# A change to a kernel

A Trainium2 kernel in raw Bass. Each change is traced through the code before it is run; then its result is given, and at the end why.

## The inputs

From the reference program:

~~~python
D_MODEL = 1024
BATCH = 1
SEQ = 512
DEPTH = 1
DEC_BATCH = 8
DEC_SEQ = 8
PAST_LEN = 4096
PAGE_SIZE = 128
GLA_HEADS = 4
GLA_DK = (D_MODEL // 2) // GLA_HEADS
GLA_DV = D_MODEL // GLA_HEADS
GLA_GATE_RANK = 16
GLA_TAU = 16.0
HGRN_EXPAND = 128
HGRN_HEADS = D_MODEL // HGRN_EXPAND
HGRN_DV = D_MODEL // HGRN_HEADS
LB_FLOOR = 1e-20
D_FF = ((8 * D_MODEL // 3 + 255) // 256) * 256
CHUNK = 64
EPS = 1e-6
SPLIT_SIZES = (
    GLA_HEADS * GLA_DK,
    GLA_HEADS * GLA_DK,
    GLA_HEADS * GLA_DV,
    GLA_HEADS * GLA_DV,
    GLA_GATE_RANK,
    HGRN_HEADS * HGRN_EXPAND,
    HGRN_HEADS * HGRN_EXPAND,
    HGRN_HEADS * HGRN_DV,
    HGRN_HEADS * HGRN_DV,
    D_MODEL,
    D_MODEL,
)
D_IN = sum(SPLIT_SIZES)
kernel_name = "gla_hgrn2_parallel_decoder_step"
_drawn_inputs = setup_inputs
def setup_inputs(seed: int = 0) -> dict:
    key = jax.random.key(seed)
    ks = jax.random.split(key, 16)
    f32 = jnp.float32
    nrm = lambda k, s, sc: jax.random.normal(k, s, f32) * sc
    gain = lambda k, s: 1.0 + 0.05 * jax.random.normal(k, s, f32)
    return {
        "x_prompt": nrm(ks[0], (BATCH, SEQ, D_MODEL), 1.0),
        "x_sample": nrm(ks[1], (DEC_BATCH, DEC_SEQ, D_MODEL), 1.0),
        "state_gla": nrm(ks[2], (DEPTH, DEC_BATCH, GLA_HEADS, GLA_DK, GLA_DV), 0.5),
        "state_hgrn": nrm(ks[3], (DEPTH, DEC_BATCH, HGRN_HEADS, HGRN_EXPAND, HGRN_DV), 0.5),
        "norm_mix_pre": gain(ks[4], (DEPTH, D_MODEL)),
        "norm_mix_post": gain(ks[5], (DEPTH, D_MODEL)),
        "norm_ffn_pre": gain(ks[6], (DEPTH, D_MODEL)),
        "norm_ffn_post": gain(ks[7], (DEPTH, D_MODEL)),
        "w_in": nrm(ks[8], (DEPTH, D_MODEL, D_IN), D_MODEL ** -0.5),
        "gla_w_lr2": nrm(ks[9], (DEPTH, GLA_GATE_RANK, GLA_HEADS * GLA_DK), GLA_GATE_RANK ** -0.5),
        "gla_b_lr": nrm(ks[10], (DEPTH, GLA_HEADS * GLA_DK), 0.1),
        "gla_onorm": gain(ks[11], (DEPTH, GLA_DV)),
        "hgrn_lb": nrm(ks[12], (DEPTH, HGRN_HEADS * HGRN_EXPAND), 0.5),
        "hgrn_onorm": gain(ks[13], (DEPTH, HGRN_DV)),
        "w_out": nrm(ks[14], (DEPTH, D_MODEL, D_MODEL), D_MODEL ** -0.5),
        "w_ffn_in": nrm(jax.random.fold_in(ks[15], 0), (DEPTH, D_MODEL, 2 * D_FF), D_MODEL ** -0.5),
        "w_ffn_out": nrm(jax.random.fold_in(ks[15], 1), (DEPTH, D_FF, D_MODEL), D_FF ** -0.5),
    }
def setup_inputs(seed=0):
    import zlib
    import numpy as np
    out = dict(_drawn_inputs(seed))
    spreads = {}
    factors = {}
    for name, (base, spread) in spreads.items():
        noise = np.random.default_rng([zlib.crc32(name.encode()), seed]).standard_normal(out[name].shape)
        drawn = base * np.exp(spread * noise) if base else spread * noise
        out[name] = __import__('jax').numpy.asarray(drawn.astype(out[name].dtype))
    for name, factor in factors.items():
        out[name] = (out[name] * factor).astype(out[name].dtype)
    return out
~~~

## The kernel

This version passes the check below. Parts that the changes do not touch are left out, as marked.

~~~python
from contextlib import ExitStack
import concourse.bass as bass
import concourse.mybir as mybir
ALU = mybir.AluOpType
ACT = mybir.ActivationFunctionType
F32 = mybir.dt.float32
F32R = mybir.dt.float32r
I32 = mybir.dt.int32
P = 128
D = 1024
KT = D // P
TP, NB, SL = 512, 8, 8
TS = NB * SL
T = TP + TS
HT = T // 2
C = 128
NC = TP // C
NT = NC + 1
GH, HH = 4, 8
GR, DVG = 16, 256
FF = 2816
FT = FF // P
EPS = 1e-6
TAU = 16.0
LEVELS = (1, 2, 4, 8, 16, 32, 64)
NL = len(LEVELS)
G = GH
ENDS = [0]
for _w in (512, 512, 1024, 1024, GR, 1024, 1024, 1024, 1024, 1024, 1024):
    ENDS.append(ENDS[-1] + _w)
GQ, GK, GV, GG, GLR, HQ, HF, HI, HG, GA, GB = ENDS[:-1]
UNITS = [(HF, 256, 0), (HF, 256, 1), (GK, 128, 0), (GQ, 128, 0), (HQ, 256, 0), (HQ, 256, 1),
         (GV, 256, 0), (GV, 256, 1), (HI, 256, 0), (HI, 256, 1),
         (GA, 256, 0), (GG, 256, 0), (GA, 256, 1), (GG, 256, 1),
         (GB, 256, 0), (HG, 256, 0), (GB, 256, 1), (HG, 256, 1)]
NU = len(UNITS)
GATE0 = 10
# ... lines 38 to 44 stand in the diff
         16: ["o0", "o1", "ss0", "o2"], 17: ["ss1", "o3", "ss2", "norm0", "norm1", "norm2", "ss3"]}
STEPS = [s for n in range(NU) for s in AFTER.get(n, [])]
NR = len(STEPS)
STEP = {name: r for r, name in enumerate(STEPS)}
assert NR % 2 == 0
def build(nc, x_prompt, x_sample, state_gla, state_hgrn, norm_mix_pre, norm_mix_post, norm_ffn_pre,
          norm_ffn_post, w_in, gla_w_lr2, gla_b_lr, gla_onorm, hgrn_lb, hgrn_onorm, w_out, w_ffn_in,
          w_ffn_out, y_prompt, y_sample, gla_prompt, gla_sample, hgrn_prompt, hgrn_sample):
    keep = ExitStack()
    def sb(name, shape, dt=F32, on=None):
        return (on or keep).enter_context(nc.sbuf_tensor(name, shape, dt))
    def sem(name):
        return keep.enter_context(nc.semaphore(name))
    x_hi = sb("x_hi", [P, KT, T], F32R)
    x_lo = sb("x_lo", [P, KT, T], F32R)
    w_raw_t = sb("w_raw_t", [P, NRAW, KT, P])
    w_hi_t = sb("w_hi_t", [P, NSPL, KT, P], F32R)
    w_lo_t = sb("w_lo_t", [P, NSPL, KT, P], F32R)
    ident = sb("ident", [P, P])
    eps_c = sb("eps_c", [P, 1])
    one_c = sb("one_c", [P, 1])
    gain = sb("gain", [P, 2, KT])
    stat = sb("stat", [P, 2, NT])
    h_t = sb("h_t", [P, NT, D])
    ps = keep.enter_context(nc.psum_tensor("ps", [P, 8, 512], F32))
    def proj(u):
        return ps[:, 2 * (u % 2):2 * (u % 2) + 2, 0:HT]
    def slot(r):
        return ps[:, 4 + 2 * (r % 2):6 + 2 * (r % 2), :].rearrange("p a b -> p (a b)")
    def halves(ap):
        return ap.rearrange("p (a b) -> p a b", a=2)
    w_raw = [sem(f"w_raw{i}") for i in range(NRAW)]
    w_hi = sem("w_hi")
    w_lo = sem("w_lo")
    unit_done = sem("unit_done")
    unit_free = sem("unit_free")
# ... lines 81 to 85 left out
    x_in = [sem(f"x_in{c}") for c in range(NT)]
# ... lines 87 to 111 left out
    o_sq = sem("o_sq")
    rst = sem("rst")
    merged_s = sem("merged_s")
    m_hi = sem("m_hi")
    v2 = lambda w: w.rearrange("o (k p) n -> p (o k) n", p=P)
    win_v, wout_v, wf1_v, wf2_v = v2(w_in), v2(w_out), v2(w_ffn_in), v2(w_ffn_out)
    xp_v = x_prompt.rearrange("o (c p) d -> c p (o d)", p=P)
    xs_v = x_sample.rearrange("b t d -> (b t) d")
    yp_v = y_prompt.rearrange("o (c p) d -> c p (o d)", p=P)
    ys_v = y_sample.rearrange("b t d -> (b t) d")
    tok = lambda c: P if c < NC else TS
    gla_v = lambda t: t.rearrange("o b h k v -> k (o b h) v").rearrange("k (b h) v -> k h b v", h=GH)
    hgrn_v = lambda t: t.rearrange("o b h k v -> k (o b h) v").rearrange("k (b h) v -> k h b v", h=HH)
    head = lambda t, i: t[:, bass.ds(i, 1), :, :].rearrange("k o b v -> k (o b) v")
    def held(eng, scratch, s, value):
        eng.wait_ge(s, value)
# ... lines 128 to 133 stand in the diff
        nc.scalar.activation(w_hi_t[:, u % NSPL, 0:nk, :], w_raw_t[:, u % NRAW, 0:nk, :],
                             ACT.Copy).then_inc(w_hi, 1)
    def split_lo(u, nk=KT):
        nc.vector.tensor_tensor(w_lo_t[:, u % NSPL, 0:nk, :], w_raw_t[:, u % NRAW, 0:nk, :],
                                w_hi_t[:, u % NSPL, 0:nk, :].bitcast(F32), ALU.subtract).then_inc(w_lo, 1)
    def unit_passes(u, out, hi, lo, nk=KT, first=True, last=True, ready=None):
        todo = [(w, x, k) for k in range(nk) for w, x in ((w_lo_t, hi), (w_hi_t, lo), (w_hi_t, hi))]
        for i, (w, x, k) in enumerate(todo):
            if ready is not None and i % 3 == 0:
                ready(k)
            for q in range(2):
                m = nc.tensor.matmul(out[:, q, :], w[:, u % NSPL, k, :], x(k, q),
                                     start=first and i == 0, stop=last and i == len(todo) - 1)
        return m
    xh = lambda k, q: x_hi[:, k, q * HT:(q + 1) * HT]
    xl = lambda k, q: x_lo[:, k, q * HT:(q + 1) * HT]
    merged_stack = ExitStack()
    merged = sb("merged", [P, KT, T], F32, merged_stack)
    sa = ExitStack()
    A = lambda name, shape, dt=F32: sb(name, shape, dt, sa)
    Z = A("Z", [P, 3, T])
    L4 = A("L4", [P, 4, T])
    T3 = A("T3", [P, 3, T])
    B = A("B", [P, 3, T])
    Q = A("Q", [P, 3, T])
    K = A("K", [P, 3, T])
    Am = A("Am", [P, NC * 3, C])
    As = A("As", [TS, 3, TS])
    v_t = A("v_t", [P, NT, 4 * P])
    k_t = A("k_t", [P, NT, 3 * P])
    sp_t = A("sp_t", [P, NC, 4 * P])
    ssg = h_t[:, 0:2, :].rearrange("p a (b v) -> p (a b) v", v=DVG)
    ssh = h_t[:, 2:4, :].rearrange("p a (b h v) -> p (a b) h v", h=2, v=P)
    Gt = A("Gt", [P, 4, T])
    E2 = A("E2", [P, 2, T])
    glr = A("glr", [GR, T])
# ... lines 170 to 175 left out
    rowm = A("rowm", [TS, NB])
# ... lines 177 to 181 left out
    dec = A("dec", [P, 3, NC + NB])
    k_flat = k_t[:, :, :].rearrange("p a b -> p (a b)")
    kblk = [t[:, :, :].rearrange("p a b -> p (a b)")[0:TS, 0:NB * P].rearrange("p (b d) -> p b d", b=NB)
            for t in (T3, B, T3)]
    over, at = {1: Z[:, :, :]}, 0
    for L in (2, 4, 8, 16, 32, 64, 128):
        blocks = (T if L <= SL else TP) // L
        over[L] = B[:, :, :].rearrange("p a b -> p (a b)")[:, at:at + 3 * blocks].rearrange("p (h n) -> p h n", h=3)
        at += 3 * blocks
    assert at <= 3 * T
    xt = [h_t[:, c, :] for c in range(NT)]
    square = v_t[:, :, :].rearrange("p a b -> p (a b)")[:, 0:D]
# ... lines 194 to 198 left out
    with block:
        @block.sync
        def _(sp):
            for c in range(NT):
                sp.dma_start(xt[c][0:tok(c), :], xp_v[c] if c < NC else xs_v).then_inc(x_in[c], 16)
# ... lines 204 to 207 left out
            with nc.sync.Fori(0, G) as j:
                j18 = sp.snap(j * NU)
                for n, (col, width, t) in enumerate(UNITS):
                    first = (j * (width // P) + (col // P + t)) * P + col % P
                    sp.wait_ge(w_lo, j18 + (n + 1))
                    load_unit(sp, n + 1, win_v[:, :, bass.ds(first, P)])
            for u in range(UB, UB + 2):
                sp.wait_ge(w_lo, u)
                load_unit(sp, u, wout_v[:, :, (u - UB) * P:(u - UB + 1) * P])
            sp.wait_ge(w_lo, UB + 2)
        @block.gpsimd
        def _(pool):
# ... lines 220 to 224 left out
            for t in (ident, ones, mask, rowm, pool_w):
                ins = nc.gpsimd.memset(t[:], 0.0 if t is ident else 1.0)
                ins.then_inc(consts, 1)
# ... lines 228 to 249 left out
            pool.wait_ge(turned, KT)
# ... lines 251 to 254 left out
            def store_states(j, heads=2):
                hold(sp_s, j * 2 + 2)
                pool.dma_start(gla_prompt.rearrange("o b h k v -> k (o b h) v")[:, bass.ds(j, 1), :],
                               sp_t[:, NC - 1:NC, 0:DVG]).then_inc(st_out, 16)
                pool.dma_start(hgrn_prompt.rearrange("o b h k v -> k (o b h) v")[:, bass.ds(2 * j, 2), :],
                               sp_t[:, NC - 1, DVG:2 * DVG].rearrange("k (h v) -> k h v", h=2)).then_inc(st_out, 16)
# ... lines 261 to 272 left out
        def _(act):
            scratch = act.alloc_register("act_scratch")
# ... lines 275 to 283 left out
            act.activation(stat[:, 1, :], stat[:, 1, :], ACT.Exp, scale=-0.5).then_inc(squared, 1)
            for u in range(2):
                act.wait_ge(w_raw[u % NRAW], loaded(u))
                split_hi(u)
            for k in range(KT):
# ... lines 289 to 291 left out
                act.activation(x_hi[:, k, :], turn_slot(ps, k)[:, 0:T], ACT.Copy, scale=gain[:, 0, k:k + 1]).then_inc(x_hi_s, 1)
            act.wait_ge(w_raw[2 % NRAW], loaded(2))
            split_hi(2)
            act.wait_ge(lb_d, 1)
            act.activation(lb[:, 1, :], lb[:, 1, :], ACT.Exp).then_inc(lb_a, 1)
            act.wait_ge(lb_d, 2)
            act.activation(lb[:, 5, :], lb[:, 5, :], ACT.Ln, scale=-1.0, bias=one_c[:, :]).then_inc(lb_a, 1)
            act.wait_ge(unit_done, 1)
            act.activation(halves(glr[:, :]), proj(0)[0:GR], ACT.Copy).then_inc(unit_free, 1)
            with nc.scalar.Fori(0, G) as j:
# ... lines 302 to 306 left out
                def freed(ins, name):
                    ins.then_inc(step_free[STEP[name] % 2], 1)
                def evacuate(n):
                    hold(unit_done, j18 + (n + 2))
                    src = proj(n + 1)
                    if n < 2:
                        if n == 0:
                            hold(merged_s, j + 1)
                        act.activation(halves(Z[:, 1 + n, :]), src, ACT.Copy).then_inc(unit_free, 1)
                    elif n == 2:
                        act.activation(halves(K[:, 0, :]), src, ACT.Copy).then_inc(unit_free, 1)
                    elif n < 6:
                        act.activation(halves(Q[:, n - 3, :]), src, ACT.Copy,
                                       scale=float(P) ** -0.5 if n == 3 else 1.0).then_inc(unit_free, 1)
                    elif n < GATE0:
                        act.activation(halves(Gt[:, n - 6, :]), src, ACT.Copy).then_inc(unit_free, 1)
                    elif n % 2 == 0:
                        hold(gate_s, j * 4 + ((n - GATE0) // 2 + 1))
                        act.activation(halves(E2[:, 0, :]), src, ACT.Sigmoid).then_inc(unit_free, 1)
                    else:
                        act.activation(halves(E2[:, 1, :]), src, ACT.Sigmoid)
                        act.activation(halves(Gt[:, (n - GATE0) // 2, :]), src, ACT.Copy).then_inc(unit_free, 1)
                def spread(h):
                    for b in range(NB):
                        ins = act.activation(kblk[h][:, b, :], k_t[0:TS, NC, h * P:(h + 1) * P], ACT.Copy, scale=rowm[:, b:b + 1])
                    ins.then_inc(kblk_s, 1)
# ... lines 333 to 337 left out
                def turn_v(d):
# ... lines 339 to 341 left out
                    ins = act.activation(v_t[0:TS, NC, d * P:(d + 1) * P], s[0:TS, TP:TP + P], ACT.Copy)
                    freed(ins, f"v{d}")
                act.preload_act_table_set("natural_log_exp_and_others")
                for n in range(NU):
# ... lines 346 to 352 left out
                    if n == 2:
# ... lines 354 to 362 left out
                        act.activation(T3[:, :, :], T3[:, :, :], ACT.Ln, bias=one_c[:, :]).then_inc(z_abs, 1)
# ... lines 364 to 398 left out
                for h in range(3):
                    step(f"norm{h}")
                    freed(act.activation(Z[:, h, :], slot(STEP[f"norm{h}"])[:, 0:T], ACT.Ln,
                                         scale=1.0 / (DVG if h == 0 else P), bias=eps_c[:, :]), f"norm{h}")
                    act.drain()
                    act.activation(Z[:, h, :], Z[:, h, :], ACT.Exp, scale=-0.5).then_inc(rst, 1)
            act.wait_ge(unit_done, UB)
            act.wait_ge(merged_s, G)
            for k in range(KT - 2):
                act.activation(x_hi[:, k, :], merged[:, k, :], ACT.Copy).then_inc(m_hi, 1)
        @block.vector
        def _(dve):
            dve.memset(eps_c[:, :], EPS)
            dve.memset(one_c[:, :], 1.0)
            dve.memset(stat[:, :, :], 1.0).then_inc(setup, 1)
            dve.drain().then_inc(w_lo, 1)
            dve.drain().then_inc(unit_free, 1)
# ... lines 416 to 420 left out
            for c in range(NT):
                dve.tensor_scalar(xt[c][0:tok(c), :], xt[c][0:tok(c), :], stat[0:tok(c), 1, c:c + 1], None, ALU.mult).then_inc(scaled, 1)
            dve.wait_ge(small, 16 * 6)
            for k in range(KT):
                dve.wait_ge(x_hi_s, k + 1)
                dve.scalar_tensor_tensor(x_lo[:, k, :], turn_slot(ps, k)[:, 0:T], gain[:, 0, k:k + 1],
                                         x_hi[:, k, :].bitcast(F32), ALU.mult, ALU.subtract).then_inc(x_lo_s, 1)
                if k in (KT - 4, KT - 1):
                    u = (KT - 4, KT - 1).index(k)
                    dve.wait_ge(w_hi, u + 1)
                    split_lo(u)
            dve.wait_ge(w_hi, 3)
            split_lo(2)
            dve.tensor_tensor(lb[:, 1, :], gain[:, 1, :], gain[:, 1, :], ALU.subtract).then_inc(lb_d, 1)
# ... lines 435 to 446 left out
            with nc.vector.Fori(0, G) as j:
# ... lines 448 to 451 left out
                def freed(ins, name):
                    ins.then_inc(step_free[STEP[name] % 2], 1)
# ... lines 454 to 457 left out
                def block_decays():
# ... lines 459 to 464 left out
                    dve.tensor_copy(dec[:, :, NC:NC + NB], over[SL][:, :, TP // SL:T // SL]).then_inc(dec_s, 1)
                def level_next(i):
# ... lines 467 to 469 left out
                    if 2 * L > SL:
# ... lines 471 to 474 left out
                        first, behind = two[:, :, :, 0:1], two[:, :, :, 1:2]
                    else:
# ... lines 477 to 479 left out
                        first, behind = two[:, :, 0:1], two[:, :, 1:2]
                    dve.tensor_tensor(qf, qf, first.broadcast_to(shape), ALU.mult)
                    ins = dve.tensor_tensor(kf, kf, behind.broadcast_to(shape), ALU.mult)
                    ins.then_inc(lvl if i < NL - 1 else qs, 1)
                def level_take(i):
# ... lines 485 to 491 left out
                    ins = dve.copy_predicated(
# ... lines 493 to 495 left out
                    if L <= 4:
                        n = TS // 2 // L
                        o = 3 * NC * C // 2
                        ins = dve.copy_predicated(
# ... lines 500 to 503 left out
                def diagonal(i):
                    step(f"diag{i}")
                    s = slot(STEP[f"diag{i}"])
                    if i < 2:
                        ins = dve.tensor_tensor(Am[:, 6 * i:6 * i + 6, :], s[:, 0:6 * C].rearrange("p (h t) -> p h t", t=C),
                                                ident[:, :].rearrange("p (o t) -> p o t", o=1).broadcast_to([P, 6, C]), ALU.mult)
                    else:
                        ins = dve.tensor_tensor(As[:, :, :], s[0:TS, 0:3 * TS].rearrange("p (h t) -> p h t", t=TS),
                                                ident[0:TS, 0:TS].rearrange("p (o t) -> p o t", o=1).broadcast_to([TS, 3, TS]), ALU.mult)
                    freed(ins, f"diag{i}")
                def gate(t):
# ... lines 515 to 517 left out
                    dve.scalar_tensor_tensor(Gt[:, t, :], Gt[:, t, :], onm[:, min(t, 2):min(t, 2) + 1], E2[:, 0, :],
                                             ALU.mult, ALU.mult).then_inc(gate_s, 1)
                dve.tensor_copy(wlr[:, :], wlr4[:, bass.ds(j * P, P)]).then_inc(lbj_s, 1)
                dve.tensor_copy(blr[:, :], blr4[:, bass.ds(j, 1)]).then_inc(lbj_s, 1)
                for a, b in ((0, 5), (1, 4)):
                    dve.tensor_copy(lbj[:, a, :], lb[:, b, bass.ds(2 * j, 2)]).then_inc(lbj_s, 1)
                dve.drain()
                for n in range(NU):
                    if 8 <= n < 8 + NL:
                        level_next(n - 8)
                    dve.wait_ge(w_hi, j18 + (n + 4))
                    split_lo(n + 3)
                    if n == 3:
# ... lines 531 to 533 left out
                        dve.tensor_tensor(K[:, 1:3, :], L4[:, 1:3, :], Z[:, 1:3, :], ALU.subtract).then_inc(l_dve, 1)
# ... lines 535 to 540 left out
                    if n == 7:
# ... lines 542 to 544 left out
                        dve.tensor_tensor(Q[:, :, :], Q[:, :, :], Z[:, :, :], ALU.mult).then_inc(lvl, 1)
# ... lines 546 to 551 left out
                    if n == 16:
                        dve.wait_ge(st_in, j * 48 + 48)
                        dve.memset(tick[:, :], 0.0)
                        for i in range(2):
# ... lines 556 to 558 left out
                            for c in (2 * i, 2 * i + 1):
                                dS = s[:, (c % 2) * 4 * P:(c % 2 + 1) * 4 * P]
                                if c == 0:
                                    ins = dve.tensor_copy(sp_t[:, 0, :], dS)
                                else:
                                    if c != 2:
                                        dve.drain()
                                    for h, (a, b) in enumerate(((0, 256), (256, 384), (384, 512))):
                                        ins = dve.scalar_tensor_tensor(sp_t[:, c, a:b], sp_t[:, c - 1, a:b], dec[:, h, c:c + 1],
# ... lines 568 to 570 left out
                def sample_states(i):
# ... lines 572 to 574 left out
                    for b in (range(4 * i, 4 * i + 4) if i < 2 else range(NB)):
                        st = ssg[:, b, :] if h == 0 else ssh[:, b, h - 1, :]
                        ins = dve.scalar_tensor_tensor(st, st, dec[:, h, NC + b:NC + b + 1],
# ... lines 578 to 593 left out
                dve.tensor_tensor(merged[:, bass.ds(2 * j, 2), :], L4[:, 0:2, :], L4[:, 2:4, :], ALU.add).then_inc(merged_s, 1)
                sample_states(3)
        @block.tensor
        def _(pe):
# ... lines 598 to 607 left out
            pe.wait_ge(w_lo, 2)
            pe.wait_ge(x_lo_s, KT - 3)
            unit_passes(0, proj(0), xh, xl, ready=lambda k: pe.wait_ge(x_lo_s, k + 1)).then_inc(unit_done, 1)
            with nc.tensor.Fori(0, G) as j:
# ... lines 612 to 615 left out
                def do_step(name):
# ... lines 617 to 666 left out
                    elif name[0] == "o":
                        d = int(name[1:])
                        h = head_of[d]
                        cols = slice(d * P, (d + 1) * P)
# ... lines 671 to 700 left out
                for n in range(NU):
                    pe.wait_ge(unit_free, j18 + (n + 1))
                    pe.wait_ge(w_lo, j18 + (n + 3))
                    unit_passes(n + 1, proj(n + 1), xh, xl).then_inc(unit_done, 1)
# ... lines 705 to 728 left out
    with nc.Block() as block:
        @block.sync
        def _(sp):
            sp.dma_start(head(hgrn_v(hgrn_sample), HH - 1), last_head).then_inc(st_last, 16)
            for u in range(UB + 2, UC + 2):
                sp.wait_ge(w_lo, u)
                src = wout_v[:, :, (u - UB) * P:(u - UB + 1) * P] if u < UC else wf1_v[:, :, (u - UC) * FF:(u - UC) * FF + P]
                load_unit(sp, u, src)
                if u == UB + 4:
                    sp.wait_ge(st_out, 80 * G - 16)
                    sp.wait_ge(st_last, 16)
                    for c in range(NT):
                        sp.dma_start(h_t[0:tok(c), c, :], xp_v[c] if c < NC else xs_v).then_inc(h_in, 16)
                    sp.dma_start(g_post[:, :], norm_mix_post.partition_broadcast(P).rearrange("p o d -> p (o d)")).then_inc(h_in, 16)
                    sp.dma_start(g_pre[:, :], norm_ffn_pre.partition_broadcast(P).rearrange("p o d -> p (o d)")).then_inc(h_in, 16)
        @block.scalar
        def _(act):
            for k in range(KT - 2, KT):
                act.activation(x_hi[:, k, :], merged[:, k, :], ACT.Copy).then_inc(m_hi, 1)
            for u in range(UB, UC):
                act.wait_ge(w_raw[(u + 2) % NRAW], loaded(u + 2))
                act.wait_ge(unit_done, u)
                split_hi(u + 2)
                act.wait_ge(unit_done, u + 1)
                act.activation(halves(mt[:, u - UB, :]), proj(u), ACT.Copy).then_inc(unit_free, 1)
            def rms(c, src, done):
                n = tok(c)
                act.activation(msq[0:n, :], src, ACT.Square, accum_out=stat[0:n, 0, c:c + 1])
                act.drain()
                act.activation(stat[0:n, 1, c:c + 1], stat[0:n, 0, c:c + 1], ACT.Ln, scale=1.0 / D, bias=eps_c[0:n, :])
                act.drain()
                act.activation(stat[0:n, 1, c:c + 1], stat[0:n, 1, c:c + 1], ACT.Exp, scale=-0.5).then_inc(done, 1)
            for i in range(NT + 2):
                if i < NT:
                    act.wait_ge(m_tok, i + 1)
                    rms(i, tok_slot(ps, i)[0:tok(i), :], m_rms)
                if 1 <= i <= NT:
                    act.wait_ge(h_s, i)
                    rms(i - 1, h_t[0:tok(i - 1), i - 1, :], h_rms)
                if i >= 2:
                    c = i - 2
                    act.wait_ge(h_turn, c + 1)
                    act.activation(x_hi[:, :, c * P:c * P + tok(c)], turned_tile(c), ACT.Copy).then_inc(f_hi, 1)
        @block.vector
        def _(dve):
            for k in range(KT):
                dve.wait_ge(m_hi, k + 1)
                dve.tensor_tensor(x_lo[:, k, :], merged[:, k, :], x_hi[:, k, :].bitcast(F32), ALU.subtract).then_inc(m_lo, 1)
            for u in range(UB, UC):
                dve.wait_ge(w_hi, u + 3)
                split_lo(u + 2)
            dve.wait_ge(h_in, 16 * (NT + 2))
            for i in range(NT + 2):
                if i < NT:
                    n, half = tok(i), hn[0:tok(i), i % 3, :]
# ... lines 784 to 786 left out
                    dve.scalar_tensor_tensor(half, tok_slot(ps, i)[0:n, :], stat[0:n, 1, i:i + 1], g_post[0:n, :],
                                             ALU.mult, ALU.mult).then_inc(m_half, 1)
                    dve.drain()
                    dve.tensor_tensor(h_t[0:n, i, :], h_t[0:n, i, :], half, ALU.add).then_inc(h_s, 1)
                if 1 <= i <= NT:
                    c = i - 1
                    n = tok(c)
                    dve.wait_ge(h_rms, c + 1)
                    dve.scalar_tensor_tensor(hn[0:n, c % 3, :], h_t[0:n, c, :], stat[0:n, 1, c:c + 1], g_pre[0:n, :],
                                             ALU.mult, ALU.mult).then_inc(hn_s, 1)
                if i >= 2:
                    c = i - 2
                    dve.wait_ge(f_hi, c + 1)
                    cols = slice(c * P, c * P + tok(c))
                    dve.tensor_tensor(x_lo[:, :, cols], turned_tile(c), x_hi[:, :, cols].bitcast(F32), ALU.subtract).then_inc(f_lo, 1)
        @block.tensor
        def _(pe):
            for u in range(UB, UC):
                pe.wait_ge(unit_free, u)
                pe.wait_ge(w_lo, u + 2)
                unit_passes(u, proj(u), xh, xl,
                            ready=(lambda k: pe.wait_ge(m_lo, k + 1)) if u == UB else None).then_inc(unit_done, 1)
            def turn_m(c):
                if c >= 4:
                    pe.wait_ge(f_lo, c - 3)
                for k in range(KT):
                    m = nc.tensor.transpose(tok_slot(ps, c)[0:tok(c), k * P:(k + 1) * P], mt[:, k, c * P:c * P + tok(c)], ident[:, :])
                m.then_inc(m_tok, 1)
            pe.wait_ge(unit_free, UC + 1)
            for c in range(4):
                turn_m(c)
            for c in range(NT):
                n = tok(c)
                if c == 2:
                    turn_m(4)
                pe.wait_ge(m_half, c + 1)
                pe.wait_ge(hn_s, c + 1)
                for k in range(KT):
                    m = nc.tensor.transpose(tok_slot(ps, c)[:, k * P:k * P + n], hn[0:n, c % 3, k * P:(k + 1) * P], ident[0:n, 0:n])
# ... lines 826 to 837 stand in the diff
    LOOPS = (FT - 1) // PAIRS
# ... lines 839 to 845 stand in the diff
                    first = sp.snap(i * (PAIRS * P) + ((n // 2 + 1) * P + n % 2 * FF))
                    sp.wait_ge(w_lo, i6 + (UC + 2 + n))
# ... lines 848 to 854 stand in the diff
            act.reg_mov(scratch, 0)
            def pair(i6, i3, p):
                for n in (2 * p, 2 * p + 1):
                    held(act, scratch, w_raw[(UC + n + 2) % NRAW], loaded(UC + n + 2, i3))
                    held(act, scratch, unit_done, i6 + (UC + n))
                    split_hi(UC + n + 2, KT)
                    held(act, scratch, unit_done, i6 + (UC + n + 1))
                    if n % 2 == 0:
                        held(act, scratch, ff_l, i3 + (p + 1))
                        act.activation(halves(fe[:, 0, :]), proj(UC + n), ACT.Sigmoid)
                        act.activation(halves(fa[:, 0, :]), proj(UC + n), ACT.Copy).then_inc(unit_free, 1)
                        act.drain().then_inc(ff_a, 1)
            with nc.scalar.Fori(0, LOOPS) as i:
                i6 = act.snap(i * 2 * PAIRS)
                i3 = act.snap(i * PAIRS)
                act.preload_act_table_set("sigmoid_and_others")
                for p in range(PAIRS):
                    pair(i6, i3, p)
            pair(2 * PAIRS * LOOPS, PAIRS * LOOPS, 0)
        @block.vector
        def _(dve):
            dve.memset(fe[:, :, 0:1], 0.0).then_inc(ff_l, 1)
            def pair(i6, i3, p, row):
                for n in (2 * p, 2 * p + 1):
                    dve.wait_ge(w_hi, i6 + (UC + n + 3))
                    split_lo(UC + n + 2)
                dve.wait_ge(ff_a, i3 + (p + 1))
                dve.tensor_tensor(fa[:, 0, :], fa[:, 0, :], fe[:, 0, :], ALU.mult)
                dve.drain()
                dve.wait_ge(unit_done, i6 + (UC + 2 * p + 2))
                dve.tensor_tensor(halves(fe[:, 0, :]), halves(fa[:, 0, :]), proj(UC + 2 * p + 1), ALU.mult).then_inc(unit_free, 1)
# ... lines 886 to 892 stand in the diff
                for p in range(PAIRS):
                    pair(i6, i3, p, bass.ds(i * PAIRS + p, 1))
            pair(2 * PAIRS * LOOPS, PAIRS * LOOPS, 0, slice(FT - 1, FT))
        @block.tensor
        def _(pe):
            def pair(i6, p):
                for n in (2 * p, 2 * p + 1):
                    pe.wait_ge(unit_free, i6 + (UC + n))
                    pe.wait_ge(w_lo, i6 + (UC + n + 2))
                    unit_passes(UC + n, proj(UC + n), xh, xl).then_inc(unit_done, 1)
            with nc.tensor.Fori(0, LOOPS) as i:
                i6 = pe.snap(i * 2 * PAIRS)
                for p in range(PAIRS):
# ... lines 906 to 1061 stand in the diff
def turn_slot(ps, k):
    return ps[:, 2 * (k % 4):2 * (k % 4) + 2, :].rearrange("p a b -> p (a b)")
def tok_slot(ps, c):
    return ps[:, 2 * (c % 4):2 * (c % 4) + 2, :].rearrange("p a b -> p (a b)")
_INS = ["x_prompt", "x_sample", "state_gla", "state_hgrn", "norm_mix_pre", "norm_mix_post", "norm_ffn_pre",
        "norm_ffn_post", "w_in", "gla_w_lr2", "gla_b_lr", "gla_onorm", "hgrn_lb", "hgrn_onorm", "w_out",
        "w_ffn_in", "w_ffn_out"]
_BY_FEATURE = ("norm_mix_pre", "gla_b_lr", "gla_onorm", "hgrn_lb", "hgrn_onorm")
_OUTS = [((1, 512, 1024), "float32"), ((8, 8, 1024), "float32"), ((1, 1, 4, 128, 256), "float32"),
         ((1, 8, 4, 128, 256), "float32"), ((1, 1, 8, 128, 128), "float32"), ((1, 8, 8, 128, 128), "float32")]
def kernel(**inputs):
    import numpy as _np
    import concourse.bacc as _bacc
    from concourse import mybir as _mybir
    from concourse.bass_utils import run_bass_kernel_spmd as _run
    nc = _bacc.Bacc("TRN2", target_bir_lowering=False, num_devices=1)
    arrays, args = {}, []
    for name in _INS:
        a = inputs[name]
        if name in _BY_FEATURE:
            a = _np.asarray(a).reshape(-1, 128).T
# ... lines 1083 to 1085 left out
    for i, (shape, dtype) in enumerate(_OUTS):
# ... lines 1087 to 1091 left out
~~~

## The check

Each version is built for the chip and then run in the instruction-level simulator with its race detector on. The run must end, and the outputs must be finite and agree with the reference within bounds. A version can fail by a data race, a semaphore race, a deadlock, NaN or inf, wrong values, a read of memory that it has not written, or a refusal by the build. The simulator fills memory that was never written with NaN and refuses most reads of bytes that still belong to an earlier tile.

## Change 1, to the kernel above

~~~diff
--- before.py
+++ after.py
@@ -38,7 +38,11 @@
 UB = 1 + G * NU
 UC = UB + D // P
 UD = UC + 2 * FT
-KCUT = ((0, 8), (8, 8), (16, 6))
+HALF = D // 2
+KPAIRS = FT // 2
+ND = 2 * KPAIRS
+ORDER = (NC, 0, 1, 2, 3)
+F_BANK = {(0, 4): 4, (0, 0): 5, (0, 1): 6, (0, 2): 7, (0, 3): 2, (1, 4): 3, (1, 0): 0, (1, 1): 1, (1, 2): 4, (1, 3): 5}
 NRAW, NSPL = 2, 3
 AFTER = {1: ["decay"], 6: ["diag0", "diag1", "diag2"], 7: ["level0", "v0"], 8: ["level1", "v1"], 9: ["level2", "v2"],
          10: ["level3", "v3"], 11: ["level4"], 12: ["level5"], 13: ["level6"], 14: ["kt0", "kt1"], 15: ["ds0", "ds1"],
@@ -128,6 +132,12 @@
         eng.reg_alu(scratch, scratch, 1, ALU.add)
     def load_unit(eng, u, src, nk=KT):
         eng.dma_start(w_raw_t[:, u % NRAW, 0:nk, :], src).then_inc(w_raw[u % NRAW], 16)
+    def rows(t):
+        return t.rearrange("p k n -> p (k n)").rearrange("p (a n) -> p a n", a=2)
+    def load_rows(eng, n):
+        u, (half, kp) = UD + n, divmod(n, KPAIRS)
+        eng.dma_start(rows(w_raw_t[:, u % NRAW, :, :]),
+                      wf2_v[:, 2 * kp:2 * kp + 2, half * HALF:(half + 1) * HALF]).then_inc(w_raw[u % NRAW], 16)
     def loaded(u, more=0):
         return more * 16 + 16 * (u // NRAW + 1)
     def split_hi(u, nk=KT):
@@ -826,12 +836,11 @@
                 m.then_inc(h_turn, 1)
     sbk.close()
     merged_stack.close()
-    act_hi = sb("act_hi", [P, FT, T], F32R)
-    act_lo = sb("act_lo", [P, FT, T], F32R)
+    act_t = sb("act_t", [P, FT, 2 * T], F32R)
+    act_hi, act_lo_s, act_lo = act_t[:, :, 0:T], act_t[:, :, T:T + TS], act_t[:, :, T + TS:2 * T]
     sc = ExitStack()
     fe = sb("fe", [P, 2, T], F32, sc)
     fa = sb("fa", [P, 2, T], F32, sc)
-    hs_out = sem("hs_out")
     ff_a = sem("ff_a")
     ff_l = sem("ff_l")
     PAIRS = 3
@@ -839,7 +848,6 @@
     with nc.Block() as block:
         @block.sync
         def _(sp):
-            sp.dma_start(ys_v, h_t[0:TS, NC, :]).then_inc(hs_out, 16)
             with nc.sync.Fori(0, LOOPS) as i:
                 i6 = sp.snap(i * 2 * PAIRS)
                 for n in range(2 * PAIRS):
@@ -848,7 +856,7 @@
                     load_unit(sp, UC + 2 + n, wf1_v[:, :, bass.ds(first, P)])
             for n in range(2):
                 sp.wait_ge(w_lo, UD + n)
-                load_unit(sp, UD + n, wf2_v[:, KCUT[n][0]:KCUT[n][0] + KCUT[n][1], 0:P], KCUT[n][1])
+                load_rows(sp, n)
         @block.scalar
         def _(act):
             scratch = act.alloc_register("act_scratch_c")
@@ -886,7 +894,8 @@
                 dve.drain()
                 dve.tensor_copy(act_hi[:, row, :], fe[:, 0:1, :])
                 dve.drain()
-                dve.tensor_tensor(act_lo[:, row, :], fe[:, 0:1, :], act_hi[:, row, :].bitcast(F32), ALU.subtract).then_inc(ff_l, 1)
+                dve.tensor_tensor(act_lo[:, row, :], fe[:, 0:1, 0:TP], act_hi[:, row, 0:TP].bitcast(F32), ALU.subtract)
+                dve.tensor_tensor(act_lo_s[:, row, :], fe[:, 0:1, TP:T], act_hi[:, row, TP:T].bitcast(F32), ALU.subtract).then_inc(ff_l, 1)
             with nc.vector.Fori(0, LOOPS) as i:
                 i6 = dve.snap(i * 2 * PAIRS)
                 i3 = dve.snap(i * PAIRS)
@@ -906,156 +915,155 @@
                     pair(i6, p)
             pair(2 * PAIRS * LOOPS, 0)
     sc.close()
-    part = sb("part", [P, KT, NT])
-    junk = x_lo[:, 0:NT, 0:P]
-    f_t = sb("f_t", [P, T])
-    f_main = sb("f_main", [P, NC, D])
-    f_tok = [f_main[:, c, :] for c in range(NC)] + [h_t[:, NC, :]]
-    h_back = w_raw_t[:, 0, :, :].rearrange("p k n -> p (k n)")
-    h_tok = [h_t[:, c, :] for c in range(NC)] + [h_back]
-    g_last = w_raw_t[:, 1, :, :].rearrange("p k n -> p (k n)")
+    part = sb("part", [P, 2, NT])
+    junk = [x_lo[:, 0:NT, 0:HALF], x_hi[:, 0:NT, 0:HALF]]
+    f_half = sb("f_half", [P, NT, HALF])
+    f_two = sb("f_two", [P, 2, HALF])
+    g_last = sb("g_last", [P, D])
+    f_raw = w_raw_t[:, :, :, :].rearrange("p s k n -> p (s k n)").rearrange("p (t n) -> p t n", n=HALF)
+    f_back = [f_raw[:, c, :] for c in range(NC)] + [f_two[:, 0, :]]
     g_in = sem("g_in")
-    h_back_s = sem("h_back_s")
+    f_done = sem("f_done")
+    f_free = sem("f_free")
+    s_lo = sem("s_lo")
+    s_sum = sem("s_sum")
     sq_s = sem("sq_s")
     sum_s = sem("sum_s")
-    ft_s = sem("ft_s")
-    ft_turn = sem("ft_turn")
-    ft_tok = sem("ft_tok")
     y_rms = sem("y_rms")
-    y_s = sem("y_s")
+    y_back = sem("y_back")
+    y_scaled = sem("y_scaled")
+    y_front = sem("y_front")
     y_out = sem("y_out")
-    TILES = 2
-    NCUT = len(KCUT)
-    BODY = TILES * NCUT
-    LOOPD = KT // TILES
+    def f_bank(half, t):
+        return ps[:, F_BANK[half, t], :]
     with nc.Block() as block:
         @block.sync
         def _(sp):
-            def loads(i6, col, ns):
-                for n in ns:
-                    k0, nk = KCUT[n % NCUT]
-                    where = col(n // NCUT)
-                    sp.wait_ge(w_lo, i6 + (UD + n))
-                    load_unit(sp, UD + n, wf2_v[:, k0:k0 + nk, where], nk)
-            with nc.sync.Fori(0, LOOPD - 1) as i:
-                i6 = sp.snap(i * BODY)
-                loads(i6, lambda t: bass.ds(sp.snap(i * (TILES * P) + t * P), P), range(2, BODY + 2))
-            i6 = (LOOPD - 1) * BODY
-            loads(i6, lambda t: slice((LOOPD - 1) * TILES * P + t * P, (LOOPD - 1) * TILES * P + (t + 1) * P), range(2, BODY))
-            sp.wait_ge(hs_out, 16)
-            sp.wait_ge(w_lo, UD + KT * NCUT)
-            sp.dma_start(g_last, norm_ffn_post.partition_broadcast(P).rearrange("p o d -> p (o d)")).then_inc(g_in, 16)
-            sp.wait_ge(w_lo, UD + KT * NCUT + 1)
-            sp.dma_start(h_back[0:TS, :], ys_v).then_inc(h_back_s, 16)
-            sp.wait_ge(h_back_s, 16)
-            for c in range(NT):
-                sp.wait_ge(y_s, c + 1)
-                sp.dma_start(yp_v[c] if c < NC else ys_v, f_tok[c][0:tok(c), :]).then_inc(y_out, 16)
-            sp.wait_ge(y_out, 16 * NT)
+            sp.dma_start(g_last[:, :], norm_ffn_post.partition_broadcast(P).rearrange("p o d -> p (o d)")).then_inc(g_in, 16)
+            for n in range(2, ND):
+                sp.wait_ge(w_lo, UD + n)
+                load_rows(sp, n)
+            for i, t in enumerate(ORDER):
+                n = tok(t)
+                out = yp_v[t] if t < NC else ys_v
+                sp.wait_ge(y_front, i + 1)
+                sp.dma_start(out[:, 0:HALF], f_half[0:n, t, :]).then_inc(y_out, 16)
+                sp.wait_ge(y_back, i + 1)
+                sp.dma_start(out[:, HALF:D], f_back[t][0:n, :]).then_inc(y_out, 16)
+            sp.wait_ge(y_out, 2 * 16 * NT)
         @block.gpsimd
         def _(pool):
             pool.wait_ge(st_out, 80 * G - 16)
+            for i, t in enumerate(ORDER):
+                n = tok(t)
+                pool.wait_ge(y_scaled, i + 1)
+                nc.gpsimd.tensor_tensor(f_half[0:n, t, :], f_half[0:n, t, :], h_t[0:n, t, 0:HALF], ALU.add).then_inc(y_front, 1)
         @block.scalar
         def _(act):
-            scratch = act.alloc_register("act_scratch_d")
-            act.reg_mov(scratch, 0)
-            def body(i6, i3, i2, last, tile):
-                for n in range(BODY):
-                    if not last or n < BODY - 2:
-                        held(act, scratch, w_raw[(UD + n + 2) % NRAW], loaded(UD + n + 2, i3))
-                        held(act, scratch, unit_done, i6 + (UD + n))
-                        split_hi(UD + n + 2, KCUT[(n + 2) % NCUT][1])
-                    if n % NCUT == NCUT - 1:
-                        m = n // NCUT
-                        held(act, scratch, unit_done, i6 + (UD + n + 1))
-                        held(act, scratch, ft_tok, i2 + (m + 2))
-                        act.activation(halves(f_t[:, :]), proj(m), ACT.Copy).then_inc(ft_s, 1)
-                    if n == NCUT + 1:
-                        squares(i2, 0, tile)
-                squares(i2, 1, tile)
-            def squares(i2, m, tile):
-                act.drain()
-                held(act, scratch, ft_turn, i2 + (m + 1))
-                for c in range(NT):
-                    n = tok(c)
-                    ins = act.activation(junk[0:n, c, :], slot(m)[0:n, c * P:(c + 1) * P], ACT.Square,
-                                         accum_out=part[0:n, tile(m), c:c + 1])
-                ins.then_inc(sq_s, 1)
-            with nc.scalar.Fori(0, LOOPD - 1) as i:
-                body(act.snap(i * BODY), act.snap(i * (BODY // NRAW)), act.snap(i * TILES), False, lambda m: bass.ds(i * TILES + m, 1))
             act.preload_act_table_set("natural_log_exp_and_others")
-            body((LOOPD - 1) * BODY, (LOOPD - 1) * BODY // NRAW, (LOOPD - 1) * TILES, True,
-                 lambda m: slice((LOOPD - 1) * TILES + m, (LOOPD - 1) * TILES + m + 1))
-            act.wait_ge(sum_s, 1)
-            act.activation(stat[:, 1, :], stat[:, 0, :], ACT.Ln, scale=1.0 / D, bias=eps_c[:, :])
-            act.drain()
-            act.activation(stat[:, 1, :], stat[:, 1, :], ACT.Exp, scale=-0.5).then_inc(y_rms, 1)
+            def squares(half):
+                for i, t in enumerate(ORDER):
+                    n = tok(t)
+                    src = f_bank(half, t)
+                    if t < NC and not (half == 0 and t == NC - 1):
+                        act.wait_ge(f_done, 4 * half + i + 1)
+                    elif t < NC:
+                        act.wait_ge(unit_done, UD + KPAIRS)
+                    else:
+                        act.wait_ge(f_done, 4 * half + 1)
+                        act.activation(f_two[0:TS, 1, :], src[TS:2 * TS, :], ACT.Copy).then_inc(s_lo, 1)
+                        act.wait_ge(s_sum, half + 1)
+                        src = f_half[:, t, :] if half == 0 else f_two[:, 0, :]
+                    act.activation(junk[half][0:n, t, :], src[0:n, :], ACT.Square, accum_out=part[0:n, half, t:t + 1]).then_inc(sq_s, 1)
+                    if half == 1:
+                        act.wait_ge(sum_s, i + 1)
+                        act.activation(stat[0:n, 1, t:t + 1], stat[0:n, 0, t:t + 1], ACT.Ln, scale=1.0 / D, bias=eps_c[0:n, :])
+                        act.drain()
+                        act.activation(stat[0:n, 1, t:t + 1], stat[0:n, 1, t:t + 1], ACT.Exp, scale=-0.5).then_inc(y_rms, 1)
+                        act.drain()
+                        act.activation(f_half[0:n, t, :], f_half[0:n, t, :], ACT.Copy, scale=stat[0:n, 1, t:t + 1]).then_inc(y_scaled, 1)
+            for n in range(ND):
+                if n + 2 < ND:
+                    u = UD + n + 2
+                    act.wait_ge(w_raw[u % NRAW], loaded(u))
+                    act.wait_ge(unit_done, u - 2)
+                    split_hi(u)
+                if n == KPAIRS - 1:
+                    squares(0)
+            squares(1)
         @block.vector
         def _(dve):
-            dve.memset(part[:, :, :], 0.0)
-            for _ in range(2):
-                dve.drain().then_inc(ft_tok, 1)
-            def body(i6, i2, last, tile):
-                for n in range(BODY):
-                    if not last or n < BODY - 2:
-                        dve.wait_ge(w_hi, i6 + (UD + n + 3))
-                        split_lo(UD + n + 2, KCUT[(n + 2) % NCUT][1])
-                    if n == NCUT + 1:
-                        take(i2, 0, tile)
-                if last:
-                    dve.wait_ge(g_in, 16)
+            def first_half():
+                for i, t in enumerate(ORDER):
+                    n = tok(t)
+                    if t == NC:
+                        dve.wait_ge(s_lo, 1)
+                        dve.tensor_tensor(f_half[0:n, t, :], f_bank(0, t)[0:n, :], f_two[0:n, 1, :], ALU.add).then_inc(s_sum, 1)
+                        dve.wait_ge(sq_s, 1)
+                        dve.tensor_tensor(f_half[0:n, t, :], f_half[0:n, t, :], g_last[0:n, 0:HALF], ALU.mult).then_inc(f_free, 1)
+                    else:
+                        dve.wait_ge(sq_s, i + 1)
+                        dve.tensor_tensor(f_half[:, t, :], f_bank(0, t), g_last[:, 0:HALF], ALU.mult).then_inc(f_free, 1)
+            def second_half():
+                for i, t in enumerate(ORDER):
+                    n = tok(t)
+                    if t == NC:
+                        dve.wait_ge(s_lo, 2)
+                        dve.tensor_tensor(f_two[0:n, 0, :], f_bank(1, t)[0:n, :], f_two[0:n, 1, :], ALU.add).then_inc(s_sum, 1)
+                    dve.wait_ge(sq_s, NT + i + 1)
+                    dve.tensor_tensor(stat[0:n, 0, t:t + 1], part[0:n, 0, t:t + 1], part[0:n, 1, t:t + 1], ALU.add).then_inc(sum_s, 1)
+                    src = f_bank(1, t) if t < NC else f_two[:, 0, :]
+                    dve.tensor_tensor(f_back[t][0:n, :], src[0:n, :], g_last[0:n, HALF:D], ALU.mult)
                     dve.drain()
-                    done = D - P
-                    dve.tensor_tensor(f_main[:, :, 0:done], f_main[:, :, 0:done],
-                                      g_last[:, 0:done].rearrange("p (o v) -> p o v", o=1).broadcast_to([P, NC, done]), ALU.mult)
-                    dve.tensor_tensor(f_tok[NC][0:TS, 0:done], f_tok[NC][0:TS, 0:done], g_last[0:TS, 0:done], ALU.mult)
-                take(i2, 1, tile, last)
-            dve.wait_ge(hs_out, 16)
-            def take(i2, m, tile, gained=False):
-                dve.wait_ge(sq_s, i2 + (m + 1))
-                s = slot(m)
-                if not gained:
-                    dve.tensor_copy(f_main[:, :, tile(m)], s[:, 0:TP].rearrange("p (c v) -> p c v", c=NC))
-                    dve.tensor_copy(f_tok[NC][0:TS, tile(m)], s[0:TS, TP:TP + P]).then_inc(ft_tok, 1)
-                    return
-                g = g_last[:, tile(m)]
-                dve.tensor_tensor(f_main[:, :, tile(m)], s[:, 0:TP].rearrange("p (c v) -> p c v", c=NC),
-                                  g.rearrange("p (o v) -> p o v", o=1).broadcast_to([P, NC, P]), ALU.mult)
-                dve.tensor_tensor(f_tok[NC][0:TS, tile(m)], s[0:TS, TP:TP + P], g[0:TS], ALU.mult).then_inc(ft_tok, 1)
-            with nc.vector.Fori(0, LOOPD - 1) as i:
-                body(dve.snap(i * BODY), dve.snap(i * TILES), False, lambda m: bass.ds(i * (TILES * P) + m * P, P))
-            base = (LOOPD - 1) * TILES * P
-            body((LOOPD - 1) * BODY, (LOOPD - 1) * TILES, True, lambda m: slice(base + m * P, base + (m + 1) * P))
-            dve.tensor_reduce(stat[:, 0, :], part[:, :, :].rearrange("p m c -> p c m"), mybir.AxisListType.X, ALU.add).then_inc(sum_s, 1)
-            dve.wait_ge(h_back_s, 16)
-            dve.wait_ge(y_rms, 1)
-            for c in range(NT):
-                n = tok(c)
-                dve.scalar_tensor_tensor(f_tok[c][0:n, :], f_tok[c][0:n, :], stat[0:n, 1, c:c + 1], h_tok[c][0:n, :],
-                                         ALU.mult, ALU.add).then_inc(y_s, 1)
+                    dve.wait_ge(y_rms, i + 1)
+                    dve.scalar_tensor_tensor(f_back[t][0:n, :], f_back[t][0:n, :], stat[0:n, 1, t:t + 1], h_t[0:n, t, HALF:D],
+                                             ALU.mult, ALU.add).then_inc(y_back, 1)
+            dve.wait_ge(g_in, 16)
+            for n in range(ND):
+                if n + 2 < ND:
+                    dve.wait_ge(w_hi, UD + n + 3)
+                    split_lo(UD + n + 2)
+                if n == KPAIRS - 1:
+                    first_half()
+            second_half()
         @block.tensor
         def _(pe):
-            def turn(i2, m):
-                pe.wait_ge(ft_s, i2 + (m + 1))
-                for c in range(NT):
-                    ins = nc.tensor.transpose(slot(m)[0:tok(c), c * P:(c + 1) * P], f_t[:, c * P:c * P + tok(c)], ident[:, :])
-                ins.then_inc(ft_turn, 1)
-            def body(i6, i2):
-                for n in range(BODY):
-                    m, cut = divmod(n, NCUT)
-                    k0, nk = KCUT[cut]
-                    pe.wait_ge(w_lo, i6 + (UD + n + 2))
-                    if cut == 0:
-                        pe.wait_ge(ft_tok, i2 + (m + 1))
-                    unit_passes(UD + n, proj(m), lambda k, q: act_hi[:, k0 + k, q * HT:(q + 1) * HT],
-                                lambda k, q: act_lo[:, k0 + k, q * HT:(q + 1) * HT], nk,
-                                first=(cut == 0), last=(cut == NCUT - 1)).then_inc(unit_done, 1)
-                    if m == 1 and cut == 0:
-                        turn(i2, 0)
-                turn(i2, 1)
-            with nc.tensor.Fori(0, LOOPD - 1) as i:
-                body(pe.snap(i * BODY), pe.snap(i * TILES))
-            body((LOOPD - 1) * BODY, (LOOPD - 1) * TILES)
+            def tile(n, t, kks, first, last):
+                u = UD + n
+                half = n // KPAIRS
+                hi, lo = rows(w_hi_t[:, u % NSPL, :, :]), rows(w_lo_t[:, u % NSPL, :, :])
+                todo = []
+                for kk in kks:
+                    k = 2 * (n % KPAIRS) + kk
+                    if t < NC:
+                        cols = slice(t * P, (t + 1) * P)
+                        todo += [(act_hi[:, k, cols], lo[:, kk, :]), (act_lo[:, k, cols], hi[:, kk, :]), (act_hi[:, k, cols], hi[:, kk, :])]
+                    else:
+                        both = act_t[:, k, TP:T + TS]
+                        todo += [(both, lo[:, kk, :]), (both, hi[:, kk, :])]
+                for i, (x, w) in enumerate(todo):
+                    m = nc.tensor.matmul(f_bank(half, t), x, w, start=first and i == 0, stop=last and i == len(todo) - 1)
+                return m
+            for n in range(ND - 2):
+                pe.wait_ge(w_lo, UD + n + 2)
+                for i, t in enumerate(ORDER):
+                    if n == 0 and t == NC - 1:
+                        pe.wait_ge(unit_free, UD + 1)
+                    if n == KPAIRS and t == 2:
+                        pe.wait_ge(f_free, 1)
+                    if n == KPAIRS and t == 3:
+                        pe.wait_ge(f_free, 2)
+                    m = tile(n, t, (0, 1), n % KPAIRS == 0, n == KPAIRS - 1)
+                    if i == NT - 1:
+                        m.then_inc(unit_done, 1)
+                    elif n == KPAIRS - 1:
+                        m.then_inc(f_done, 1)
+            pe.wait_ge(w_lo, UD + ND)
+            for i, t in enumerate(ORDER):
+                tile(ND - 2, t, (0, 1), False, False)
+                if i == 0:
+                    pe.wait_ge(w_lo, UD + ND + 1)
+                tile(ND - 1, t, (0, 1), False, True).then_inc(f_done, 1)
     keep.close()
 CONSTS = 5 + 1 + 2 * NL + 2
 SETUP = 1
~~~

### Trace

**Step 1. Hunks in order.**
- Constants: `KCUT` goes; `HALF`=512, `KPAIRS`=11, `ND`=22, `ORDER`=(4,0,1,2,3) and `F_BANK` arrive. UB=73, UC=81, UD=125.
- Helpers: `rows`, `load_rows`, on `w_raw_t` and `w_raw`.
- `act_hi`/`act_lo` become views of `act_t` [P,22,1152]; `hs_out` and its store of `h_t` go.
- FFN-in block: its last two loads become `load_rows`; the DVE low part becomes two writes.
- Output block rewritten: `part`, `junk`, `f_half`, `f_two`, `g_last`, `f_back`; new semaphores `f_done`, `f_free`, `s_lo`, `s_sum`, `y_back`, `y_scaled`, `y_front`; loops unrolled; tokens now sit on partitions; banks 0 to 7.

**Step 2. Space.** `act_t` takes 22·1152·4 = 101376 B, the same as two [P,22,576] tensors. After `sc.close()` the old tensors took 160 + 2304 + 16384 = 18848 B. The new ones take 40 + 10240 + 4096 + 4096 = 18472 B, so the total shrinks.

**Step 3. Layout of `act_t`.** Columns 0:576 are hi, 576:640 are low samples, 640:1152 are low prompt tokens. `act_t[:, k, TP:T + TS]` is 512:640, which is 64 hi samples then 64 low samples. DVE writes `fe[:, 0:1, 0:TP]` to 640:1152 and `TP:T` to 576:640, and hi whole after a drain. Every column of all 22 rows is written. `ff_l` sits on the second subtraction, so ACT's rewrite of `fe` follows both reads on DVE's strict FIFO.

**Step 4. Weights.** A raw slot holds 8·128 = 1024 floats, viewed as 2×512. Unit 125+n gets K tiles 2kp and 2kp+1 and one half of the columns. The PE uses k = 2·(n%11)+kk, with `lo[:, kk, :]` of shape [128,512]. n=0 gives k 0,1; n=10 gives 20,21; n=11 gives 0,1 of half 1. This agrees with the feature order of `act_t`.

**Step 5. Matmul legality and value.** The stationary operand is 128×128, the moving operand 128×512, the output one bank. For prompt tiles the products are hi·lo, lo·hi and hi·hi. For the sample tile, partitions 0:64 hold hi·(lo+hi) and 64:128 hold lo·(lo+hi); their sum is the full product. `start` is true only on the first matmul of n=0 and n=11 in each bank, with one group per bank, so the Trainium skill's rule on `first_mm` clearing a whole bank harms no neighbour.

**Step 6. Split pipeline.** `w_lo` is u+2 once unit u is split. Load u waits `w_lo`≥u, meaning unit u−2 is split. ACT waits `unit_done`≥u−2, so unit u−3 is done and slot u%3 is free. For u=127: loaded(127)=16·64, unit_done≥125. Last trip n=19: u=146, unit_done≥144, given by n=18. The PE waits 127 at n=0, 146 at n=19, then 147 and 148; the final `w_lo` is 1+147 = 148. `unit_done` stops at 145, enough for every wait.

**Step 7. Can the first half deadlock?** PE at n=10 needs `w_lo` 137, from DVE's trip n=8. It raises `f_done` to 4 and `unit_done` to 136. ACT at n=10 issues split_hi(137) before `squares(0)`; DVE then has `w_hi` 138 and enters `first_half`. ACT: f_done 1, copy, s_lo 1; DVE: s_sum 1; ACT: sq_s 1; DVE: f_free 1. Tiles 0,1,2 wait f_done 2,3,4, and tile 3 waits unit_done 136. PE at n=11 needs only `w_lo` 138, from DVE's n=9, and f_free 1 and 2. No cycle arises.

**Step 8. Banks.** The last FFN units 123 and 124 used banks 2,3 and 0,1. Bank 2 is first written at n=0, t=3, after `unit_free`≥126: one initial increment plus 125 units, so all reads are over. Banks 3, 0, 1 come later. Half 1 reuses bank 4 for t=2 after f_free 1 and bank 5 for t=3 after f_free 2; those increments are the DVE reads that follow ACT's reads through `s_lo` or `sq_s`. Banks 6, 7, 2 are not rewritten. ACT and DVE never read one bank at once, since `sq_s` or `s_lo` stands between them.

**Step 9. Second half.** `f_done` goes 5 to 9, matching 4·half+i+1. `f_two[:,1]` is rewritten after ACT saw s_sum 1, which follows DVE's read. DVE writes `f_two[:,0]`, s_sum 2; ACT squares it, sq_s 6; only then does DVE scale it in place. `sum_s` i+1 releases Ln and Exp, `y_rms` i+1 releases DVE. ACT's in-place `f_half` scale follows `sum_s`, a DVE increment behind all of `first_half`. ACT drains before using `stat` as scale.

**Step 10. `f_back` over `w_raw_t`.** Four 512-float pieces fill both raw slots. Could a load or split still use them? DVE has passed split_lo(146), which needed `w_hi` 147, which needed ACT's wait on the last loads. The loads and ACT's splits are finished; for DVE's own split reads the proof runs on through the PE's last `w_lo` wait, `f_done` and `sq_s`.

**Step 11. Block boundary.** The `g_last` DMA is issued at once; `part` and `f_half` cover old `fe`/`fa`; `junk` covers `x_lo`/`x_hi`, which the PE read. Does anything order these? The removed `sp.dma_start(ys_v, h_t[0:TS, NC, :])` opened its block with no wait on the `h_s` add, and the version was race-free, so a block's end must order all engines. For `junk`, ACT also waits on `f_done`, behind every FFN matmul in PE program order.

**Step 12. Rest of the block.** Pool adds two SBUF operands starting at partition 0, after `y_scaled`; no PSUM. ACT's copy moves partitions 64:128 to 0:64, quadrant-aligned. The DVE sample add has one PSUM input. `part` is read only at 0:n, where `accum_out` wrote it; dropping the memset leaves no unwritten read. Squares are taken before the gain, both halves are summed, scaled by 1/D. `h_t[:, NC]` is no longer overwritten, so dropping the `h_back` reload is sound. The ten stores end at `y_out` 160. DVE's `g_in` wait precedes every `g_last` read. Copy, Square, Ln and Exp are functions the previous output block already ran under the same preloaded set.

**Step 13. Weighing.** No fault was found. The riskiest access is the reuse of banks 4 and 5 at n=11, closed by `pe.wait_ge(f_free, 1)` and `pe.wait_ge(f_free, 2)`. Next is `f_back` over the raw slots, closed by DVE's last `w_hi` wait for the loads and ACT's splits, and by `w_lo` 148, `f_done` and `sq_s` for DVE's own split reads. What remains is a builder rule on the cross-partition copy or on the block boundary. The forecast is a pass.

Verdict before the run: it passes the check (chance of passing: 87 in 100).

### Result

The version passed the check. It also gave the right result on a Trainium2 chip.

## Why change 1 passed

A near version failed with a data race:

~~~text
RaceCondition: Single-core race (core 0)
WRITE(x_lo) without proper synchronization with prior op WRITE(x_lo) which is Activation instruction #573, but this WRITE is only synchronized with Activation instructions through #572.
Prior Instruction I-4367 : ACT Activation wait:S[s_sum]>=1 out=[dt.float32r@x_lo_set:[[4608, 64], [1, 512]], dt.float32@part_set+4:[[10, 64], [1, 1]]] in=[dt.float32@f_half_set+2048:[[2560, 64], [1, 512]], 0, 1, 0] func=ActivationFunctionType.Square  update:S[sq_s]++1
[cut]
~~~

From that version to this one:

~~~diff
--- before.py
+++ after.py
@@ -917,5 +917,5 @@
     sc.close()
     part = sb("part", [P, 2, NT])
-    junk = x_lo[:, 0, 0:HALF]
+    junk = [x_lo[:, 0:NT, 0:HALF], x_hi[:, 0:NT, 0:HALF]]
     f_half = sb("f_half", [P, NT, HALF])
     f_two = sb("f_two", [P, 2, HALF])
@@ -975,5 +975,5 @@
                         act.wait_ge(s_sum, half + 1)
                         src = f_half[:, t, :] if half == 0 else f_two[:, 0, :]
-                    act.activation(junk[0:n, :], src[0:n, :], ACT.Square, accum_out=part[0:n, half, t:t + 1]).then_inc(sq_s, 1)
+                    act.activation(junk[half][0:n, t, :], src[0:n, :], ACT.Square, accum_out=part[0:n, half, t:t + 1]).then_inc(sq_s, 1)
                     if half == 1:
                         act.wait_ge(sum_s, i + 1)
~~~

The easiest place to break was the discarded main output of the ten `ACT.Square` instructions. In the near version `junk = x_lo[:, 0, 0:HALF]` gave all ten the same bytes. The message names the sample tile's Square: `wait:S[s_sum]>=1`, 64 partitions, input at `f_half_set+2048`, which is token tile 4. A later `WRITE(x_lo)` is synchronized only through Activation #572, not #573. That write is likely the next Square, for tile 0: its only wait is on `f_done`, a PE count, so nothing waited for the first write.

The rule comes from the message: two ACT writes of the same bytes need a completion wait or drain between them. Here `junk[half][0:n, t, :]` gives half 0 five rows of `x_lo` and half 1 five rows of `x_hi`, so all ten outputs are disjoint. The earlier passing kernel had a slot per `c` and `act.drain()` at the head of `squares`.

Nothing reads these squares; only `accum_out` matters, and each goes to its own `part` cell. Wrong results on a chip from the near version are therefore unlikely, though not run.

The other tight places hold: banks 4 and 5 are reused only after `f_free` 1 and 2, and `f_back` covers the raw weight slots only after the last split.

The trace in hindsight. The forecast was right, but the decisive place was not tested. Step 11 asks only whether `junk` clashes with earlier PE reads, never whether the ten Square outputs overlap each other; that is where the near version failed. Steps 6 to 10 carry the verdict on slots, banks and waits, and their numbers recount.

Step 8 is false in "those increments are the DVE reads": `f_free` 1 sits on the in-place scaling of `f_half`, while the read of bank 4 carries `s_sum` 1. The order still holds through `sq_s` 1.

Step 11's block-end ordering was inferred from the earlier version's pass. The pass settles step 13's doubts about the cross-partition copy and the block boundary.

To carry over. When a loop of activations keeps only `accum_out`, check the discarded main output as a real write: give each instruction its own bytes, or put a drain or completion wait between two that share them.
